# A change to a kernel

A Trainium2 kernel in raw Bass. Each change is traced through the code before it is run; then its result is given, and at the end why.

## The inputs

From the reference program:

~~~python
D_MODEL = 2048
BATCH = 1
SEQ = 256
DEPTH = 2
MIX = D_MODEL
D_MLA = MIX // 2
D_CONV = MIX - D_MLA
N_HEADS = 8
NOPE_DIM = 128
ROPE_DIM = 64
V_DIM = D_MLA // N_HEADS
QK_DIM = NOPE_DIM + ROPE_DIM
Q_LORA = 512
KV_LORA = 256
ROPE_THETA = 10000.0
Q_BLOCK = 128
CONV_K = 31
IN_COLS = Q_LORA + KV_LORA + ROPE_DIM + D_MLA + 2 * D_CONV + D_CONV
EPS = 1e-6
DEPTH_2 = 1
GRID_W = 64
D_MIX = D_MODEL
NH_A = 4
DH_A = D_MIX // 2 // NH_A
W_A = NH_A * DH_A
NH_B = 8
DH_B = (D_MIX - W_A) // NH_B
W_B = NH_B * DH_B
CHUNK = 64
WIN_ROWS_MAX = 8
WIN_COLS = 16
D_FF = ((8 * D_MODEL // 3 + 255) // 256) * 256
CONV_W = 3
N_MOD = 6
N_GATES = 4 * NH_A
IN_SIZES = (W_A, W_A, W_A, W_A, N_GATES, W_B, W_B, W_B)
IN_COLS_2 = sum(IN_SIZES)
IN_SPLITS = tuple(int(s) for s in np.cumsum(IN_SIZES)[:-1])
_drawn_inputs = setup_inputs
def setup_inputs(seed=0):
    out = dict(first_inputs(seed))
    for name, value in second_inputs(seed + 1).items():
        if name != "x":
            out[name + "_2"] = value
    return out
def setup_inputs(seed=0):
    import zlib
    import numpy as np
    out = dict(_drawn_inputs(seed))
    spreads = {}
    factors = {'ada_b': 2.794,
     'q_lat_g': 8.0,
     'kv_lat_g': 3.987,
     'q_norm_g': 8.0,
     'k_norm_g': 8.0,
     'glu_b': 8.0,
     'dw_b': 5.653,
     'conv_ln_g': 3.042,
     'conv_ln_b': 8.0,
     'b_pw': 5.612,
     'g_norm1_2': 8.0,
     'g_head_a_2': 45.2,
     'rpb_2': 8.0,
     'g_norm2_2': 8.0,
     'conv_b_2': 23.698,
     'g_final_2': 8.595}
    for name, (base, spread) in spreads.items():
        noise = np.random.default_rng([zlib.crc32(name.encode()), seed]).standard_normal(out[name].shape)
        drawn = base * np.exp(spread * noise) if base else spread * noise
        out[name] = __import__('jax').numpy.asarray(drawn.astype(out[name].dtype))
    for name, factor in factors.items():
        out[name] = (out[name] * factor).astype(out[name].dtype)
    return out
~~~

## The kernel

This version passes the check below. Parts that the changes do not touch are left out, as marked.

~~~python
from contextlib import ExitStack
import math
import concourse.bass as bass
from concourse import mybir
F32 = mybir.dt.float32
F32R = mybir.dt.float32r
I32 = mybir.dt.int32
ALU = mybir.AluOpType
ACT = mybir.ActivationFunctionType
AX_X = mybir.AxisListType.X
P = 128
T = 256
TT = T // P
DM = 2048
KT = DM // P
LAYERS = 2
NH = 8
NOPE, ROPE, QLORA, KVLORA = 128, 64, 512, 256
QK = NOPE + ROPE
HALF = ROPE // 2
DC = 1024
CT = DC // P
TAPS = 31
NHA, DHA = 4, 256
DFF = 5632
FT = DFF // P
# ... lines 27 to 31 left out
CB = 256
UK = 4
UNIT = UK * CB
WB = 512
RAW, PARTS = 8, 4
GROUP = 2048
AC = 1024
CB2 = GROUP // AC
AU = DM * CB2 // P
AC_T = AC // P
ASLOTS = 4
FSLOTS = 8
# ... lines 44 to 49 stand in the diff
STAGES = NH + 5
GAP_MOD = {1: 4, 2: 7, 3: 10}
GAP_FIRST = 6
ZEROED_EARLY = (2,)
ZEROED_POOL = (5, 11)
# ... lines 55 to 62 left out
class Product:
    def __init__(self, name, weights, blocks, cols, units, body, kind, hi, lo, col, ada=None, early=False, last_early=False,
                 by_pool=False):
        self.name, self.weights, self.blocks, self.cols = name, weights, blocks, cols
        self.native, self.unsplit = lo is None, 0
        self.units, self.body, self.kind, self.hi, self.lo = units, body, kind, hi, lo
        self.col, self.ada = col, ada
        self.early, self.last_early, self.by_pool = early, last_early, by_pool
        self.u0 = self.b0 = 0
    def unit(self, i, k, u):
        per = self.body * len(self.units)
        fixed = self.u0 + k * len(self.units) + u
        return i * per + fixed, fixed
def program(nc, a, out):
    ctx = ExitStack()
    base = -(-nc.sbuf_base // 32) * 32
    with ctx:
        def at(name, kb, shape, dt=F32):
            return nc.alloc_sbuf_tensor_at(name, shape, dt, offset=base + int(kb * 1024))
# ... lines 82 to 91 left out
        q_tok = at("q_tok", 80, [P, TT, NH, QK])
        k_tok = at("k_tok", 92, [P, TT, NH, QK])
        v_tok = at("v_tok", 104, [P, TT, DC])
        k_sq = at("k_sq", 80, [P, TT * NH, QK])
        probT = at("probT", 96, [P, 2, TT, T])
        m_hi = at("m_hi", 96, [P, CT, T], F32R)
        m_lo = at("m_lo", 104, [P, CT, T], F32R)
        ident = at("ident", 112, [P, P])
        ones_and_halves = at("ones_and_halves", 112.5, [P, P + CB2])
        ones, halves_of = ones_and_halves[:, 0:P], ones_and_halves[:, P:P + CB2]
        par = at("par", 113 + 32 / 1024, [P, 568])
# ... lines 103 to 124 left out
        g_qk = at("g_qk", W0 + 26, [P, LAYERS, 2, ROPE])
        rope_tab = at("rope_tab", W0 + 27, [P, 2, 4, TT, HALF])
        dwT = at("dwT", W0 + 29, [P, LAYERS, CT, TAPS])
        cosT = at("cosT", W0 + 31, [P, TT, HALF])
        sinT = at("sinT", W0 + 31.25, [P, TT, HALF])
        krope = at("krope", W0 + 31.5, [P, TT, ROPE])
# ... lines 131 to 136 stand in the diff
        sq3 = at("sq3", W0 + 28, [P, 3, 2, T])
        sq_of = {1: sq12, 2: sq12, 3: sq3}
        kropeT = at("kropeT", W1 + 8, [ROPE, T])
        UW = TAPS - 1 + T
        u_pad = at("u_pad", W1 + 16, [P, CT, UW])
        ropet = at("ropet", W1 + 16, [P, 4, TT, NH, HALF])
        logit = at("logit", W1 + 16, [P, HEADS_AHEAD, TT, T])
        par_rows = at("par_rows", W1 + 16, [P, 5, P])
        c_raw = at("c_raw", W1 + 20, [P, 2, AU])
        W2 = W1 + 16 + CT * UW * 4 / 1024
        lat = at("lat", W2, [P, 6, T])
        lat_sq = at("lat_sq", W1, [P, 6, T])
        dw_rows = at("dw_rows", W2, [TAPS, LAYERS, DC])
        qnT = at("qnT", W2, [P, NH, T])
        knT = at("knT", W2 + 8, [P, NH, T])
        qrT = at("qrT", W2 + 16, [P, NH, T])
        krT = at("krT", W2 + 24, [P, NH, T])
        k_ropet = at("k_ropet", W1 + 16, [P, 4, TT, HALF])
        q_sq = at("q_sq", W1 + 21, [P, 2 * TT, QK])
        ln_sq = at("ln_sq", W2 + 12, [P, CT, T])
        sig = at("sig", W2 + 24, [P, 2, T])
        conv = at("conv", W2 + 24, [P, CT, T])
# ... lines 159 to 162 left out
        qaT = at("qaT", B1, [P, CT, T])
        qbT = at("qbT", B1 + 8, [P, NH, T])
        kbT = at("kbT", B1 + 16, [P, NH, T])
        vb_tok = at("vb_tok", B1 + 24, [P, TT, DC])
# ... lines 167 to 170 left out
        hA = at("hA", B1 + 16, [P, CT, T])
        kaT = at("kaT", B1 + 24, [P, CT, T])
        va_tok = at("va_tok", B1 + 32, [P, TT, DC])
        oaT = at("oaT", B1 + 40, [P, CT, T])
        hA_sq = at("hA_sq", B1 + 48, [P, 2, T])
        hstd = at("hstd", B1 + 50, [P, 2, T])
        hA_hi = at("hA_hi", B1 + 52, [P, CT, T], F32R)
        hA_lo = at("hA_lo", B1 + 16, [P, CT, T], F32R)
# ... lines 179 to 196 left out
        x_rows = at("x_rows", 80, [P, TT, DM])
        y_rows = at("y_rows", 64, [P, TT, DM])
        gate_row = at("gate_row", 96, [P, DM])
        final_row = at("final_row", 104, [P, DM])
# ... lines 201 to 205 left out
        gate_dram = nc.dram_tensor("gate_dram", [DM], F32).ap()
# ... lines 207 to 211 left out
        w_split = sem("w_split")
# ... lines 213 to 249 left out
        qk_ready = sem("qk_ready")
# ... lines 251 to 259 left out
        mix_ready = sem("mix_ready")
# ... lines 261 to 294 left out
        y_last = sem("y_last")
        full = [(k, UK) for k in range(0, KT, UK)]
        prods = []
        def product(*args, **kw):
            g = Product(*args, **kw)
            if prods:
                g.u0 = prods[-1].u0 + prods[-1].blocks * len(prods[-1].units)
                g.b0 = prods[-1].b0 + prods[-1].blocks
                g.unsplit = prods[-1].unsplit + prods[-1].native * prods[-1].blocks * len(prods[-1].units)
            prods.append(g)
            return g
        def plain(start):
            return lambda i, k, B: start + (i * B + k) * CB
        O_ROPE, O_GATE = QLORA + KVLORA, QLORA + KVLORA + ROPE
        O_U, O_CG = O_GATE + DC, O_GATE + 3 * DC
        G = {}
        for l in range(LAYERS):
            wi = a["w_in"][l]
            G["lat", l] = product("lat", wi, 3, CB, full, 3, "a", h_hi, h_lo, plain(0), ada=(2 + 3 * l, 0, 1))
            G["krope", l] = product("krope", wi, 1, ROPE, full, 1, "s", h_hi, h_lo, plain(O_ROPE), ada=(2 + 3 * l, 12, 1))
            G["ua", l] = product("ua", wi, 4, CB, full, 2, "a", h_hi, h_lo,
                                 lambda i, k, B: O_U + i * CB + (1 - k) * DC, ada=(2 + 3 * l, 16, 1))
            G["ub", l] = product("ub", wi, 4, CB, full, 2, "a", h_hi, h_lo,
                                 lambda i, k, B: O_U + 2 * CB + i * CB + (1 - k) * DC, ada=(3 + 3 * l, 0, 1))
            G["gate", l] = product("gate", wi, 4, CB, full, 4, "a", h_hi, h_lo, plain(O_GATE), by_pool=True)
            G["cgate", l] = product("cgate", wi, 4, CB, full, 4, "a", h_hi, h_lo, plain(O_CG), by_pool=True)
            G["kv", l] = product("kv", a["w_kv_up"][l], 8, CB, [(0, 2)], 8, "b", lat[:, 4:6, :], None, plain(0))
            G["q", l] = product("q", a["w_q_up"][l], 4, 2 * QK, [(0, 2), (2, 2)], 4, "b",
                                lat[:, 0:4, :], None, lambda i, k, B: (i * B + k) * 2 * QK,
# ... lines 324 to 332 stand in the diff
        O_KA, O_VA, O_OA, O_G = DC, 2 * DC, 3 * DC, 4 * DC
        O_QB = O_G + 4 * NHA
        G["qb"] = product("qb", w2, 4, CB, full, 2, "a", h_hi, h_lo, plain(O_QB))
        G["kb"] = product("kb", w2, 4, CB, full, 2, "a", h_hi, h_lo, plain(O_QB + DC), ada=(8, 0, 1))
        G["vb"] = product("vb", w2, 4, CB, full, 2, "b", h_hi, h_lo, plain(O_QB + 2 * DC), ada=(8, 16, 1))
        G["qa"] = product("qa", w2, 4, CB, full, 4, "a", h_hi, h_lo, plain(0))
        G["ka"] = product("ka", w2, 4, CB, full, 2, "a", h_hi, h_lo, plain(O_KA), ada=(9, 0, 1))
        G["va"] = product("va", w2, 4, CB, full, 2, "b", h_hi, h_lo, plain(O_VA), ada=(9, 16, 1))
        G["oa"] = product("oa", w2, 4, CB, full, 2, "a", h_hi, h_lo, plain(O_OA), ada=(10, 0, 1))
        G["mg"] = product("mg", w2, 1, 4 * NHA, full, 1, "s", h_hi, h_lo, plain(O_G))
        G["out2b"] = product("out2b", a["w_out_2"][0, DC:2 * DC], 8, CB, full[0:2], 8, "a", qbT, None, plain(0),
                             ada=(10, 16, 1))
        G["out2a"] = product("out2a", a["w_out_2"][0, 0:DC], 8, CB, full[0:2], 4, "a", hA_hi, hA_lo,
                             plain(0), last_early=True)
        G["upa"] = product("upa", a["w_up_2"][0], 2 * UP_FIRST, CB, full, 2, "a", h_hi, h_lo,
                           lambda i, k, B: i * CB + (1 - k) * DFF, ada=(11, 0, 0.5), early=True)
        G["upb"] = product("upb", a["w_up_2"][0], FT - 2 * UP_FIRST, CB, full, 2, "a", h_hi, h_lo,
                           lambda i, k, B: UP_FIRST * CB + i * CB + (1 - k) * DFF, early=True)
        G["down"] = product("down", a["w_down_2"][0], DM // WB, WB, [(k, 2) for k in range(0, FT, 2)], DM // WB, "b",
                            G_hi, G_lo, lambda i, k, B: (i * B + k) * WB)
        after = {id(g): n for g, n in zip(prods, prods[1:] + [None])}
        PA, PB, PC = 236, 348, 476
        PQ = PC + 2 * FT
# ... lines 356 to 362 left out
        for l in range(LAYERS):
# ... lines 364 to 374 left out
        X_TR, PAR_TR, KR_TR, QK_TR, Y_TR = 0, 8, [11, 28], [12, 29], 45
        par_sources = []
        for l in range(LAYERS):
# ... lines 378 to 381 left out
        par_sources.append([a["conv_w_2"][0, 1], a["conv_w_2"][0, 2]]
                           + [a[n][l, 0:NOPE] for l in range(LAYERS) for n in ("q_norm_g", "k_norm_g")])
        n_const = sum(len(v) for v in par_sources) + 3 * LAYERS + 2
# ... lines 385 to 432 left out
        def wait_out(e, g):
            for p in range(2):
                e.wait_ge(g_free[p], 2 * ((g.b0 + g.blocks + 1 - p) // 2))
# ... lines 436 to 444 left out
        def tile_of(t, i, k, q, B, first=0):
            return t[:, bass.ds(i * (2 * B) + (2 * k + q + first), 1), :].rearrange("p a b -> p (a b)")
        def col_of(t, i, k, q, B, first):
            return t[:, bass.ds(i * (2 * B) + (2 * k + q + first), 1)]
# ... lines 449 to 465 left out
        def _(sp):
# ... lines 467 to 469 left out
            def ada_load(n, m, fixed):
                slot = fixed % ASLOTS
                src = rows_of(n)[:, :, bass.ds(m, 1), :]
                sp.dma_start((ada_late if n == 11 else ada_raw)[:, slot:slot + 1, :], src).then_inc(ada_loaded[slot], 16)
            def load(g, i, k, before=None, _=None, __=None):
                if g is G["upa"] and before[0] is not g:
                    sp.wait_ge(hA_ready, NHA)
                for u, (k0, nk) in enumerate(g.units):
# ... lines 478 to 480 left out
                    src = g.weights.rearrange("(k p) n -> p k n", p=P)[
                        :, k0:k0 + nk, bass.ds(g.col(i, k, g.body), g.cols)]
                    dst = w_raw[:, fixed % RAW, 0:nk * g.cols].rearrange("p (k n) -> p k n", k=nk)
                    sp.dma_start(dst, src).then_inc(w_loaded[fixed % RAW], 16)
                    for m, j, row, f, _ in ada_pieces(before, u, len(g.units)):
                        if before[0] is G["upa"]:
                            wait_full(sp, G["out2a"], 1, G["out2a"].body - 1)
# ... lines 488 to 494 left out
            load(prods[0], 0, 0)
            for g in prods:
                ahead(sp, g, load, none)
            early = DM - WB
            for t in range(TT):
                sp.wait_ge(y_last, t + 1)
                sp.dma_start(out[0, t * P:(t + 1) * P, early:DM], y_rows[:, t, early:DM]).then_inc(stored, 16)
# ... lines 502 to 505 left out
        def _(pool):
# ... lines 507 to 511 left out
            pool.memset(ident[:], 0.0).then_inc(ident_zero, 1)
            pool.wait_ge(ident_zero, 1)
            pool.affine_select(out=ident[:], in_=ident[:], compare_op=ALU.not_equal, fill=1.0, base=0,
# ... lines 515 to 522 left out
            def split_low(g):
                pool.wait_ge(w_split, g.unit(0, 0, 0)[0] - g.unsplit)
                for k in range(g.blocks):
                    for u, (k0, nk) in enumerate(g.units):
                        n, fixed = g.unit(0, k, u)
                        sz = nk * g.cols
                        pool.wait_ge(w_hi_done, n + 1 - g.unsplit)
                        pool.tensor_tensor(w_lo[:, fixed % PARTS, 0:sz], w_raw[:, fixed % RAW, 0:sz],
                                           w_hi[:, fixed % PARTS, 0:sz].bitcast(F32), ALU.subtract).then_inc(w_split, 1)
            pool.wait_ge(mask_done, 1)
            for l in range(LAYERS):
                split_low(G["gate", l])
                split_low(G["cgate", l])
                wait_out(pool, G["pw", l])
# ... lines 537 to 542 stand in the diff
            wait_out(pool, G["outm", LAYERS - 1])
            link(pool.memset(lower[:], 0.0))
            for t in range(TT):
                ins = pool.affine_select(out=lower[:, t, :], in_=lower[:, t, :], compare_op=ALU.is_ge,
                                         fill=FAR, base=-P * t, pattern=[[1, T]], channel_multiplier=-1)
# ... lines 548 to 556 left out
            for r in range(ROWS):
                g0 = GRID * (r % 2)
                for h in range(NH):
                    src = bass.AP(rpb_pad.tensor, (h * (2 * WIN_ROWS - 1) + WIN_ROWS - 1 - r) * PAD,
# ... lines 561 to 592 left out
        def _(act):
# ... lines 594 to 598 left out
            for n, v in enumerate((a["c"], a["c_2"])):
                act.dma_start(c_raw[:, n, :], v[0].rearrange("(k j) -> k j", j=AU).unsqueeze(1).to_broadcast(
                    [DM // AU, CB2, AU])).then_inc(c_loaded, 16)
# ... lines 602 to 610 left out
            for l in range(LAYERS):
                act.dma_start(dw_rows[:, l, :], a["dw_w"][l]).then_inc(const_loaded, 16)
                for s, v in enumerate((a["q_norm_g"], a["k_norm_g"])):
                    act.dma_start(g_qk[:, l, s, :], v[l, NOPE:QK].partition_broadcast(P)).then_inc(const_loaded, 16)
# ... lines 615 to 617 left out
            def tr_copy(n, dst, gain=1.0):
                act.wait_ge(tr_ready, n + 1)
                sz = 1
                for d in dst.shape[1:]:
                    sz *= d
                src = ring3[n % 3][0:dst.shape[0], 0:sz]
                if len(dst.shape) == 3:
                    src = src.rearrange("p (a b) -> p a b", b=dst.shape[2])
                act.activation(dst, src, ACT.Copy, scale=gain).then_inc(tr_read, 1)
# ... lines 627 to 643 left out
            def halves(g, dst, func, bias_of=None, view=lambda x: x, beside=None):
                def finish(i, k):
                    wait_full(act, g, i, k)
                    for q in range(2):
                        kw = {} if bias_of is None else {"bias": bias_of(i, k, q)}
                        freed(act.activation(dst(i, k, q), view(half(g, k, q)), func, **kw), g, k)
                ahead(act, g, prep, finish, beside)
            def narrow(g, dst):
                def finish(i, k):
                    wait_full(act, g, i, k)
                    for q in range(2):
                        cols = slice(q * P, (q + 1) * P)
                        freed(act.activation(dst[:, cols], half(g, k, 0)[:, cols], ACT.Copy), g, k)
# ... lines 657 to 673 left out
            def squares(g, r):
                def finish(i, k):
                    if k == 0 and isinstance(i, int):
# ... lines 677 to 700 left out
            def split_hi(src, hi):
                act.activation(hi, src, ACT.Copy).then_inc(mix_hi_done, 1)
            for b in range(8):
                tr_copy(X_TR + b, xT[:, 2 * b:2 * b + 2, :])
            norm_root(0, scr)
            tr_copy(PAR_TR, par[:, 0:PB])
            tr_copy(PAR_TR + 1, par[:, PB:PB + 220])
            tr_copy(PAR_TR + 2, dwT[:].rearrange("p l c k -> p (l c k)"))
# ... lines 709 to 711 left out
            prep(prods[0], 0, 0)
            for l in range(LAYERS):
# ... lines 714 to 720 left out
                def gate_of_u(i, k, g, l=l, p0=p0):
# ... lines 722 to 725 left out
                    for q in range(2):
                        ins = act.activation(sig[:, q, :], half(g, k, q), ACT.Sigmoid,
                                             bias=par[:, bass.ds(i * 2 + p0 + 78 + q + (4 if g is G["ub", l] else 0), 1)])
                        freed(ins, g, k)
                ahead(act, G["ua", l], prep, lambda i, k: gate_of_u(i, k, G["ua", l]))
                tr_copy(KR_TR[l], krope[:])
# ... lines 732 to 737 left out
                halves(G["cgate", l], lambda i, k, q: cgate[:, 2 * k + q, :], ACT.Silu)
                g = G["kv", l]
                def kv_out(i, k, g=g):
                    wait_full(act, g, i, k)
                    for q in range(2):
                        src = half(g, k, q)
                        act.activation(k_sq[:, q * NH + k, 0:NOPE], src[:, 0:NOPE], ACT.Square, accum_out=ss[:, 0, q * NH + k:q * NH + k + 1])
                        act.activation(k_tok[:, q, k, 0:NOPE], src[:, 0:NOPE], ACT.Copy)
                        freed(act.activation(v_tok[:, q, k * P:(k + 1) * P], src[:, NOPE:2 * NOPE], ACT.Copy), g, k)
                ahead(act, g, prep, kv_out)
                for t in range(TT):
                    ins = act.activation(k_sq[:, t, NOPE:QK], krope[:, t, :], ACT.Square, accum_out=ss_rope[:, t:t + 1])
# ... lines 750 to 752 left out
                def qk_root(s):
                    act.activation(ss[:, s, :], ss[:, s, :], ACT.Sqrt, scale=1.0 / QK,
                                   bias=eps_t[:]).then_inc(qk_std, 1)
                def channel_norm(_, n, l=l, p0=p0):
                    if n == VAR_STEP + 1:
                        stat_wait(act, f"var{l}")
                        act.activation(rstd[:, 0, :], stat[:, 0:T], ACT.Sqrt, scale=1.0 / DC,
                                       bias=eps_t[:]).then_inc(stat_read, 1)
                    if n == VAR_STEP + 3:
                        for c in range(CT):
                            if c % 4 == 0:
                                act.wait_ge(ln_scaled, 2 * l + c // 4 + 1)
                            act.activation(conv[:, c, :], conv[:, c, :], ACT.Silu, scale=par[:, p0 + 94 + c:p0 + 95 + c],
                                           bias=par[:, p0 + 102 + c:p0 + 103 + c]).then_inc(un_ready, 1)
# ... lines 767 to 769 left out
                act.activation(k_tok[:, :, :, NOPE:QK], krope[:].unsqueeze(2).to_broadcast([P, TT, NH, ROPE]),
                               ACT.Copy).then_inc(k_rope_out, 1)
                g = G["q", l]
                def q_out(i, k, g=g, l=l):
# ... lines 774 to 776 left out
                    for q in range(2):
                        src = half(g, k, q)
                        for j in range(2):
                            n = q * NH + 2 * k + j
                            ins = act.activation(q_sq[:, 2 * q + j, :], src[:, j * QK:(j + 1) * QK], ACT.Square,
                                                 accum_out=ss[:, 1, n:n + 1])
                        if q:
                            ins.then_inc(q_squared, 1)
                        freed(act.activation(q_tok[:, q, 2 * k:2 * k + 2, :], src.rearrange("p (h d) -> p h d", h=2),
                                             ACT.Copy), g, k)
                ahead(act, g, prep, q_out, channel_norm)
                act.wait_ge(q_squared, g.body * (l + 1))
# ... lines 789 to 798 stand in the diff
                    if s >= STAGES:
                        act.wait_ge(o_read, NH * (l + 1))
                        j = 4 * (s - STAGES)
                        if j < CT:
                            split_hi(gate[:, j:j + 4, :], m_hi[:, j:j + 4, :])
                ahead(act, G["outca", l], prep, none, attend_and_split)
                ahead(act, G["outcb", l], prep, none, lambda _, s: attend_and_split(_, s + HALF_STEPS))
                squares(G["outm", l], l + 1)
# ... lines 807 to 810 left out
            halves(G["vb"], lambda i, k, q: vb_tok[:, q, bass.ds(i * (2 * CB) + k * CB, CB)], ACT.Copy)
            attend = attention(2, logit2, probT2)
            halves(G["qa"], lambda i, k, q: tile_of(qaT, i, k, q, 4), ACT.Copy, beside=attend)
            act.wait_ge(o_read, NH * 3)
            halves(G["ka"], lambda i, k, q: tile_of(kaT, i, k, q, 2), ACT.Copy)
            halves(G["va"], lambda i, k, q: va_tok[:, q, bass.ds(i * (2 * CB) + k * CB, CB)], ACT.Copy)
# ... lines 817 to 855 left out
            def head_high(h):
                act.wait_ge(hA_ready, h + 1)
                split_hi(hA[:, 2 * h:2 * h + 2, :], hA_hi[:, 2 * h:2 * h + 2, :])
# ... lines 859 to 862 left out
            squares(G["out2a"], 3)
            norm(3, scr2, 9)
            def glu_act(i, k, g, i0):
                for q in range(2):
                    if k == 0:
                        wait_read(act, g, i, 0, q)
                        act.activation(glu[:, q, :], glu[:, q, :], ACT.Gelu,
                                       bias=par[:, bass.ds(i * 2 + 2 * i0 + PB + 40 + q, 1)]).then_inc(glu_out, 1)
# ... lines 871 to 875 left out
            def rows_in(_, v):
                b = v - ROWS_FIRST - 2
                if 0 <= b < 8:
                    tr_copy(Y_TR + b, x_rows[:, b // 4, WB * (b % 4):WB * (b % 4) + WB])
# ... lines 880 to 887 left out
            act.activation(rsums[:, 0, :], sums[:, 0, :], ACT.Sqrt, scale=1.0 / DM, bias=eps_t[:]).then_inc(row_root, 1)
            act.wait_ge(row_scale, 1)
            for t in range(TT):
                act.activation(y_rows[:, t, 0:DM - WB], y_rows[:, t, 0:DM - WB], ACT.Copy,
                               scale=negmax[:, 0, t:t + 1]).then_inc(y_scaled, 1)
        @block.vector
        def _(dve):
# ... lines 895 to 902 left out
            def ada_add(n, j, m, fixed, rounds):
# ... lines 904 to 906 left out
                dve.scalar_tensor_tensor(out=acc, in0=(ada_late if n == 11 else ada_raw)[:, slot, :],
                                         scalar=c_act[:, 0 if n < 6 else 1, bass.ds(m, 1)],
                                         in1=acc, op0=ALU.mult, op1=ALU.add).then_inc(ada_used, 1)
            def mod_out(n):
                stat_wait(dve, f"mod{n}")
                b = groups[n][2]
                ins = dve.tensor_tensor(by_half(mod[:, n, :]), summed_halves(stat), by_half(par[:, b:b + KT]), ALU.add)
# ... lines 914 to 922 left out
                    dve.scalar_tensor_tensor(out=acc, in0=first_slot(slot)[:, 0, :], scalar=c_act[:, 0, j:j + 1],
                                             in1=acc, op0=ALU.mult, op1=ALU.add).then_inc(ada_used, 1)
            def prep(g, i, k, before=None, beside=None, done=None):
                for u, (k0, nk) in enumerate(g.units):
                    n, fixed = g.unit(i, k, u)
                    if done is not None and u == min(len(g.units), PARTS) - 1 - before[0].last_early > 0:
                        done()
                    if not g.native and not g.by_pool:
                        dve.wait_ge(w_hi_done, n + 1 - g.unsplit)
                        sz = nk * g.cols
                        dve.tensor_tensor(w_lo[:, fixed % PARTS, 0:sz], w_raw[:, fixed % RAW, 0:sz],
                                          w_hi[:, fixed % PARTS, 0:sz].bitcast(F32), ALU.subtract).then_inc(w_split, 1)
                    for piece in ada_pieces(before, u, len(g.units)):
                        ada_add(*piece)
                    if beside is not None:
                        for v in units_beside(before, u, len(g.units)):
# ... lines 939 to 951 left out
            def norm(r, buf, gain, scale, shift):
                if r:
                    norm_root(r)
                if r in GAP_MOD:
                    dve.wait_ge(gap_summed, r)
                    b = groups[GAP_MOD[r]][2]
                    link(dve.tensor_tensor(by_half(mod[:, GAP_MOD[r], :]), summed_halves(bankO), by_half(par[:, b:b + KT]), ALU.add))
                if scale is not None:
                    link(dve.scalar_tensor_tensor(out=gainA[:], in0=mod[:, scale, :], scalar=1.0,
                                                  in1=par[:, gain:gain + KT], op0=ALU.add, op1=ALU.mult))
                    per_tile = gainA[:]
                else:
                    per_tile = par[:, gain:gain + KT]
# ... lines 965 to 1003 left out
            def split_lo(src, hi, lo):
                splits[0] += 1
                dve.wait_ge(mix_hi_done, splits[0])
                dve.tensor_tensor(lo, src, hi.bitcast(F32), ALU.subtract).then_inc(mix_ready, 1)
# ... lines 1008 to 1012 left out
            def is_last(g, i, k):
                return isinstance(i, int) and i == g.blocks // g.body - 1 and k == g.body - 1
# ... lines 1015 to 1036 left out
            dve.reduce_sum(halves_of, ident[:].rearrange("p (k c) -> p c k", c=CB2), AX_X).then_inc(halves_done, 1)
# ... lines 1038 to 1061 left out
            prep(prods[0], 0, 0)
            for l in range(LAYERS):
# ... lines 1064 to 1068 left out
                def value_of_u(i, k, g, l=l, p0=p0):
# ... lines 1070 to 1074 left out
                    for q in range(2):
                        dst = u_pad[:, bass.ds(i * 2 + q + first, 1), TAPS - 1:UW].rearrange("p a b -> p (a b)")
                        ins = dve.scalar_tensor_tensor(out=dst, in0=half(g, k, q),
                                                       scalar=par[:, bass.ds(i * 2 + p0 + 70 + q + first, 1)],
# ... lines 1079 to 1083 left out
                for j in range(6):
                    ins = dve.scalar_tensor_tensor(out=lat[:, j, :], in0=lat[:, j, :], scalar=par[:, p0 + 64 + j:p0 + 65 + j],
# ... lines 1086 to 1088 left out
                def convolve(steps, l=l, p0=p0):
                    for n in steps:
                        pair, k = divmod(n, TAPS)
                        for c in range(2):
# ... lines 1093 to 1096 left out
                            if k == 0:
                                ins = dve.tensor_scalar(acc, src, w, par[:, p0 + 86 + ch:p0 + 87 + ch], ALU.mult, ALU.add)
                            else:
                                dve.wait_ge(conv_tap, CT * TAPS * l + 2 * (n - 1) + c + 1)
# ... lines 1101 to 1105 left out
                conv_steps, split = CT // 2 * TAPS, 2 * len(full) * 4
                through(G["gate", l], none, lambda _, v: convolve(range(2 * v, 2 * v + 2)))
                mod_out(3 * l + 2)
                through(G["cgate", l], none, lambda _, v: convolve(range(split + 6 * v, min(split + 6 * v + 6, conv_steps))))
                through(G["kv", l])
                stat_wait(dve, f"mean{l}")
                dve.wait_ge(conv_tap, CT * TAPS * (l + 1))
                mean = stat[:, 0:T].unsqueeze(1).to_broadcast([P, CT, T])
                dve.scalar_tensor_tensor(out=conv[:], in0=mean, scalar=-1.0 / DC, in1=conv[:], op0=ALU.mult,
# ... lines 1115 to 1128 left out
                def k_rotate(l=l):
                    dve.wait_ge(qk_squared, l + 1)
                    rotate(krope[:, :, 0:HALF], krope[:, :, HALF:ROPE], [rope_tab[:, 1, j] for j in range(4)],
# ... lines 1132 to 1135 left out
                def k_scale(l=l):
# ... lines 1137 to 1139 left out
                    for t in range(TT):
                        for h in range(NH):
                            ins = dve.tensor_scalar(k_tok[:, t, h, :], k_tok[:, t, h, :],
                                                    ss[:, 0, t * NH + h:t * NH + h + 1], None, ALU.mult)
                    ins.then_inc(qk_ready, 1)
                def q_rotate(l=l):
                    wait_out(dve, G["q", l])
                    dve.wait_ge(q_squared, G["q", l].body * (l + 1))
                    rotate(q_tok[:, :, :, NOPE:NOPE + HALF], q_tok[:, :, :, NOPE + HALF:QK],
                           [rope_tab[:, 0, j].unsqueeze(2).to_broadcast([P, TT, NH, HALF]) for j in range(4)],
                           [ropet[:, j] for j in range(4)]).then_inc(qk_ready, 1)
                def q_root(l=l):
                    dve.wait_ge(qk_std, 2 * l + 2)
                    link(dve.reciprocal(ss[:, 1, :], ss[:, 1, :]))
                    link(dve.tensor_scalar(ss[:, 1, :], ss[:, 1, :], QK ** -0.5, None, ALU.mult))
# ... lines 1155 to 1165 left out
                g = G["pw", l]
                def pw_out(i, k, g=g, p0=p0):
                    wait_full(dve, g, i, k)
                    for q in range(2):
                        c = 2 * k + q
                        freed(dve.scalar_tensor_tensor(out=cgate[:, c, :], in0=half(g, k, q),
                                                       scalar=par[:, p0 + 110 + c:p0 + 111 + c], in1=cgate[:, c, :],
                                                       op0=ALU.add, op1=ALU.mult), g, k)
                    if k == 0:
                        q_rotate()
# ... lines 1176 to 1181 stand in the diff
                                   lambda h, o: dve.tensor_tensor(gate[:, h, :], o, gate[:, h, :], ALU.mult))
                def attend_and_split(_, s, attend=attend):
                    attend(0, s)
                    j = 4 * (s - STAGES - 1)
                    if 0 <= j < CT:
                        split_lo(gate[:, j:j + 4, :], m_hi[:, j:j + 4, :], m_lo[:, j:j + 4, :])
                through(G["outca", l], residual(G["outca", l], 3 * l + 2), attend_and_split)
                through(G["outcb", l], residual(G["outcb", l], 3 * l + 2, DM // 2 // P),
                        lambda _, s: attend_and_split(_, s + HALF_STEPS))
                mod_out(3 * l + 3)
                through(G["outm", l], residual(G["outm", l], 3 * l + 2, r=l + 1), squares_before_last(G["outm", l], l + 1))
# ... lines 1193 to 1199 left out
            attend = attention(2, logit2, lambda h: [(slice(0, TT), P ** -0.5)], lambda h: bias[:, :, h].rearrange("p t r c -> p t (r c)"),
                               lambda h, o: dve.tensor_copy(flip(qbT[:, h, :])[:, :, ::-1], flip(o)))
            def attend_and_sum(_, s, attend=attend):
                attend(_, s)
# ... lines 1204 to 1238 left out
            def head_output(n):
# ... lines 1240 to 1248 left out
                dst = hA[:, 2 * h:2 * h + 2, :] if d == 0 else htmp[:]
                dve.tensor_tensor(dst, pairT(bankO[:]), inv, ALU.mult).then_inc(num_read, 1)
# ... lines 1251 to 1274 left out
            def head_norm(h):
                dve.wait_ge(stat_read, USE[f"hA{h}"] + 1)
                link(dve.reciprocal(hstd[:, h % 2, :], hstd[:, h % 2, :]))
                for c in (2 * h, 2 * h + 1):
                    ins = dve.scalar_tensor_tensor(out=hA[:, c, :], in0=hA[:, c, :], scalar=par[:, PB + c:PB + c + 1],
# ... lines 1280 to 1283 left out
            def head_low(h):
                split_lo(hA[:, 2 * h:2 * h + 2, :], hA_hi[:, 2 * h:2 * h + 2, :], hA_lo[:, 2 * h:2 * h + 2, :])
# ... lines 1286 to 1291 left out
            through(G["out2a"], residual(G["out2a"], 8, r=3), squares_before_last(G["out2a"], 3))
            norm(3, scr2, PB + 8, 10, 9)
            def glu_dve(i, k, g, i0):
                wait_full(dve, g, i, k)
                for q in range(2):
                    if k == 0:
                        src, acc = half(g, k, q), glu[:, q, :]
                        w = [par[:, bass.ds(i * 2 + 2 * i0 + first + q, 1)] for first in (PB + 84, PC, PC + FT)]
# ... lines 1300 to 1351 left out
        def _(pe):
            def multiply(g, beside=None, ready=None, by_tile=False):
                def step(i, k):
                    b = g.b0 + k
                    if b >= 2:
                        pe.wait_ge(g_free[b % 2], i * g.body + 2 * (b // 2))
                    for u, (k0, nk) in enumerate(g.units):
                        n, fixed = g.unit(i, k, u)
                        tiles = by_tile and k == 0
                        if ready is not None and k == 0 and not by_tile:
                            pe.wait_ge(ready[0], ready[1](k0 + nk))
                        if g.native:
                            wait_loaded(pe, g, i, k, u)
                            slots = [w_raw[:, fixed % RAW]]
                        else:
                            pe.wait_ge(w_split, n + 1 - g.unsplit)
                            slots = [w_hi[:, fixed % PARTS], w_lo[:, fixed % PARTS]]
                        ws = [w[:, 0:nk * g.cols].rearrange("p (k n) -> p k n", k=nk) for w in slots]
                        qs, ts = range(1 if g.kind == "s" else 2), range(nk)
                        order = [(q, t) for t in ts for q in qs] if tiles else [(q, t) for q in qs for t in ts]
                        for q, t in order:
                            if tiles and q == 0:
                                pe.wait_ge(ready[0], ready[1](k0 + t + 1))
                            kt = k0 + t
                            if g.kind == "s":
                                pick = lambda w, x: (w[:, t, :], x[:, kt, :])
                            elif g.kind == "a":
                                pick = lambda w, x: (w[:, t, q * P:(q + 1) * P], x[:, kt, :])
                            else:
                                pick = lambda w, x: (x[:, kt, q * P:(q + 1) * P], w[:, t, :])
                            parts = [(ws[0], g.hi)] if g.native else [(ws[0], g.hi), (ws[0], g.lo), (ws[1], g.hi)]
                            for j, (w, x) in enumerate(parts):
                                left, right = pick(w, x)
                                last = pe.matmul(half(g, k, q), left, right, start=(kt == 0 and j == 0),
                                                 stop=(u == len(g.units) - 1 and t == nk - 1 and j == len(parts) - 1))
                        last.then_inc(w_used, 1)
                        if beside is not None:
                            beside(i, k * len(g.units) + u)
                bodies(pe, g, step)
# ... lines 1391 to 1435 left out
            def attention(at_, scores, v_of, lg, pt, skip=False):
                def stage(_, s):
# ... lines 1438 to 1453 left out
                    if 0 <= h < NH:
# ... lines 1455 to 1458 left out
                        for kt in range(TT):
                            for t in range(kt if skip else 0, TT):
                                last = pe.transpose(bankT[:, kt * T + t * P:kt * T + (t + 1) * P],
                                                    lg[:, n % HEADS_AHEAD, t, kt * P:(kt + 1) * P], ident[:])
# ... lines 1463 to 1467 left out
            for b in range(8):
                dst = tr_bank(X_TR + b)
                for j in range(2):
                    for t in range(TT):
                        kt = 2 * b + j
                        last = pe.transpose(dst[:, j * T + t * P:j * T + (t + 1) * P], x_tok[:, t, kt * P:(kt + 1) * P], ident[:])
# ... lines 1474 to 1476 left out
            for b, ss_ in enumerate(((0, 1, 2), (3, 4))):
                dst = tr_bank(PAR_TR + b)
                c = 0
                for s in ss_:
                    n = sum(v.shape[0] for v in par_sources[s]) // P
                    last = pe.transpose(dst[:, c:c + n], par_rows[0:n, s, :], ident[0:n, 0:n])
                    c += n
                last.then_inc(tr_ready, 1)
            dst = tr_bank(PAR_TR + 2)
            for l in range(LAYERS):
                for c in range(CT):
                    j = (l * CT + c) * TAPS
                    last = pe.matmul(dst[:, j:j + TAPS], dw_rows[:, l, c * P:(c + 1) * P], ident[0:TAPS, 0:TAPS],
# ... lines 1490 to 1494 left out
            for l in range(LAYERS):
                if l:
                    norm(l)
                multiply(G["lat", l], ready=(h_ready, lambda t: KT * l + t), by_tile=True)
                multiply(G["krope", l])
                multiply(G["ua", l])
                wait_out(pe, G["krope", l])
                dst = tr_bank(KR_TR[l])
                for t in range(TT):
                    last = pe.transpose(dst[:, t * ROPE:(t + 1) * ROPE], kropeT[:, t * P:(t + 1) * P], ident[0:ROPE, 0:ROPE])
# ... lines 1505 to 1511 left out
                multiply(G["ub", l])
                reduce_mod(3 * l + 2)
                multiply(G["gate", l])
                def mean(pair, l=l):
                    if pair == 0:
                        stat_write(pe, f"mean{l}")
                    pe.wait_ge(conv_tap, CT * TAPS * l + 2 * TAPS * (pair + 1))
                    for c in (2 * pair, 2 * pair + 1):
                        last = pe.matmul(stat[:, 0:T], ones[:], conv[:, c, :], start=(c == 0), stop=(c == CT - 1))
                    if pair == CT // 2 - 1:
                        last.then_inc(stat_ready, 1)
                multiply(G["cgate", l], lambda _, n: mean(MEAN_STEPS.index(n)) if n in MEAN_STEPS else None)
                pe.wait_ge(lat_ready, l + 1)
                multiply(G["kv", l])
                def variance(_, n):
                    if n == LAST_MEAN_STEP:
                        mean(CT // 2 - 1)
                    if n == VAR_STEP:
                        pe.wait_ge(ln_squared, l + 1)
                        summed(f"var{l}", [ln_sq[:, c, :] for c in range(CT)])
                multiply(G["q", l], variance)
# ... lines 1533 to 1546 stand in the diff
                    for t in range(TT):
                        keys = (t + 1) * P
                        o = bankS[:, t * T:t * T + keys]
                        pe.matmul(o, qnT[:, h, t * P:(t + 1) * P], knT[:, h, 0:keys], start=True, stop=False)
                        last = pe.matmul(o, qrT[:, h, t * P:(t + 1) * P], krT[:, h, 0:keys],
                                         start=False, stop=True)
                    return last
# ... lines 1554 to 1563 stand in the diff
            multiply(G["vb"])
            wait_out(pe, G["vb"])
            def scores2(h):
                for t in range(TT):
                    last = pe.matmul(bankS[:, t * T:(t + 1) * T], qbT[:, h, t * P:(t + 1) * P], kbT[:, h, :],
                                     start=True, stop=True)
                return last
            attend = attention(2, scores2, lambda h, kt: vb_tok[:, kt, h * P:(h + 1) * P], logit2, probT2)
            def attend_and_sum(_, s, attend=attend):
                attend(_, s)
                if s == MOD_STEP:
                    reduce_mod(8)
            multiply(G["qa"], attend_and_sum)
            multiply(G["ka"])
            multiply(G["va"])
            multiply(G["oa"])
            multiply(G["mg"])
# ... lines 1581 to 1584 left out
            def mlstm(_, s):
                if s == 0:
                    for kind, dst in enumerate((bankT, bankS)):
                        for d in range(2):
                            c = 2 * NHA * d + NHA * kind
                            last = pe.matmul(dst[0:NHA, d * T:(d + 1) * T], ident[0:4 * NHA, c:c + NHA], g_T[:],
                                             start=True, stop=True)
                    last.then_inc(rows_ready, 1)
                elif s == MLSTM_FIRST:
# ... lines 1594 to 1596 left out
                    for d in range(2):
                        for t in range(TT):
                            j = (d * TT + t) * NHA
                            last = pe.matmul(stat[:, j:j + NHA], i_row[:, d, t * P:(t + 1) * P], ident[0:NHA, 0:NHA],
# ... lines 1601 to 1629 left out
                                c = h * DHA + j * P
                                last = pe.matmul(bankO[:, j * T:(j + 1) * T], va_tok[:, t, c:c + P], wts[:, d, t, :],
                                                 start=(t == 0), stop=(t == TT - 1))
                        last.then_inc(num_ready, 1)
            wait_out(pe, G["mg"])
# ... lines 1635 to 1641 stand in the diff
            multiply(G["upb"])
            pe.wait_ge(G_ready, FT)
            def rows_out(_, v):
                b = v - len(G["down"].units) - ROWS_FIRST
                if 0 <= b < 8:
                    dst = tr_bank(Y_TR + b)
                    for j in range(4):
                        kt = 4 * (b % 4) + j
                        last = pe.transpose(dst[:, j * P:(j + 1) * P], xT[:, kt, (b // 4) * P:(b // 4 + 1) * P], ident[:])
                    last.then_inc(tr_ready, 1)
            multiply(G["down"], rows_out)
_INS = ["x", "c", "positions", "ada_w", "ada_b", "norm_g", "w_in", "q_lat_g", "w_q_up", "kv_lat_g", "w_kv_up",
        "q_norm_g", "k_norm_g", "glu_b", "dw_w", "dw_b", "conv_ln_g", "conv_ln_b", "w_pw", "b_pw", "w_out",
        "c_2", "w_ada_2", "b_ada_2", "g_norm1_2", "w_in_2", "b_gates_2", "g_head_a_2", "rpb_2", "w_out_2",
        "g_norm2_2", "w_up_2", "conv_w_2", "conv_b_2", "w_down_2", "g_final_2"]
def kernel(**inputs):
# ... lines 1658 to 1662 left out
    arrays["in_inv_freq"] = (1.0 / (np.float32(ROPE_THETA) ** (np.arange(0, ROPE, 2, dtype=np.float32) / np.float32(ROPE)))).astype(np.float32)
    a = {n[3:]: nc.dram_tensor(n, v.shape, mybir.dt.from_np(v.dtype), kind="ExternalInput").ap()
         for n, v in arrays.items()}
    out = nc.dram_tensor("out_0", (1, T, DM), F32, kind="ExternalOutput").ap()
# ... lines 1667 to 1669 left out
~~~

## The check

Each version is built for the chip and then run in the instruction-level simulator with its race detector on. The run must end, and the outputs must be finite and agree with the reference within bounds. A version can fail by a data race, a semaphore race, a deadlock, NaN or inf, wrong values, a read of memory that it has not written, or a refusal by the build. The simulator fills memory that was never written with NaN and refuses most reads of bytes that still belong to an earlier tile.

## Change 1, to the kernel above

~~~diff
--- before.py
+++ after.py
@@ -44,6 +44,7 @@
 PAD = 2 * GRID - 1
 HEADS_AHEAD = 4
 MLSTM_FIRST = 3
+CG_STEPS = (8, 11)
 MEAN_STEPS = (2, 8, 13)
 LAST_MEAN_STEP = 1
 VAR_STEP = 3
@@ -131,6 +132,8 @@
         W1 = W0 + 32
         mixsrc = at("mixsrc", W1, [P, KT, T])
         gate, cgate = mixsrc[:, 0:CT, :], mixsrc[:, CT:KT, :]
+        cg_lo = at("cg_lo", W1 + 8, [P, CT, T], F32R)
+        cg_hi = at("cg_hi", 80, [P, CT, T], F32R)
         scr = at("scr", W1, [P, KT, T])
         x_tok = at("x_tok", W1, [P, TT, DM])
         sq12 = at("sq12", W1 + 16, [P, 3, 2, T])
@@ -324,9 +327,9 @@
                                 ada=(3 + 3 * l, 16, 1))
             G["pw", l] = product("pw", a["w_pw"][l], 4, CB, full[0:2], 4, "a", conv, None, plain(0),
                                  ada=(3 + 3 * l, 24, 1))
-            G["outca", l] = product("outca", a["w_out"][l, DC:2 * DC], 4, CB, full[0:2], 4, "a", cgate, None, plain(0),
+            G["outca", l] = product("outca", a["w_out"][l, DC:2 * DC], 4, CB, full[0:2], 4, "a", cg_hi, cg_lo, plain(0), by_pool=True,
                                     ada=(4 + 3 * l, 0, 2))
-            G["outcb", l] = product("outcb", a["w_out"][l, DC:2 * DC], 4, CB, full[0:2], 4, "a", cgate, None, plain(DM // 2),
+            G["outcb", l] = product("outcb", a["w_out"][l, DC:2 * DC], 4, CB, full[0:2], 4, "a", cg_hi, cg_lo, plain(DM // 2), by_pool=True,
                                     ada=(4 + 3 * l, 16, 2))
             G["outm", l] = product("outm", a["w_out"][l, 0:DC], 8, CB, full[0:2], 4, "a", m_hi, m_lo, plain(0), last_early=True)
         w2 = a["w_in_2"][0]
@@ -537,6 +540,8 @@
                 link(pool.memset(qrT[ROPE:P], 0.0))
                 pool.memset(krT[ROPE:P], 0.0).then_inc(rope_padded, 1)
                 pool.wait_ge(rope_padded, l + 1)
+                split_low(G["outca", l])
+                split_low(G["outcb", l])
                 if l + 1 < LAYERS:
                     pool.wait_ge(gap_summed, l + 1)
                     pool.memset(acc_of(GAP_MOD[l + 1] + 1)[:], 0.0).then_inc(ada_zeroed, 1)
@@ -789,10 +794,15 @@
                 qk_root(1)
                 ahead(act, G["pw", l], prep, none)
                 for b in range(16):
-                    dst = (qnT, knT, qrT, krT)[b // 4]
-                    c = PQ + 2 * l + b // 4
-                    tr_copy(QK_TR[l] + b, dst[0:(P, ROPE)[b // 8], 2 * (b % 4):2 * (b % 4) + 2, :],
-                            par[:, c:c + 1] if b < 8 else 1.0)
+                    x, rope = b // 8, b // 4 % 2
+                    dst = ((qnT, qrT), (knT, krT))[x][rope]
+                    c = PQ + 2 * l + x
+                    tr_copy(QK_TR[l] + b, dst[0:(P, ROPE)[rope], 2 * (b % 4):2 * (b % 4) + 2, :],
+                            1.0 if rope else par[:, c:c + 1])
+                    if b in CG_STEPS:
+                        wait_out(act, G["pw", l])
+                        j = 4 * CG_STEPS.index(b)
+                        split_hi(cgate[:, j:j + 4, :], cg_hi[:, j:j + 4, :])
                 attend = attention(l, logit, probT)
                 def attend_and_split(_, s, l=l, attend=attend):
                     attend(0, s)
@@ -1176,6 +1186,8 @@
                     if k == 1:
                         q_root()
                 through(g, pw_out)
+                for j in (0, 4):
+                    split_lo(cgate[:, j:j + 4, :], cg_hi[:, j:j + 4, :], cg_lo[:, j:j + 4, :])
                 dve.wait_ge(mask_done, 1)
                 attend = attention(l, logit, lambda h: [(slice(t, t + 1), ss[:, 1, t * NH + h:t * NH + h + 1]) for t in range(TT)],
                                    lambda h: causal[:],
@@ -1533,14 +1545,14 @@
                 multiply(G["pw", l], ready=(un_ready, lambda t: CT * l + t))
                 wait_out(pe, G["q", l])
                 for b in range(16):
-                    if b in (4, 8):
-                        pe.wait_ge(qk_ready, 2 * l + b // 4)
+                    if b == 4:
+                        pe.wait_ge(qk_ready, 2 * l + 2)
                     dst = tr_bank(QK_TR[l] + b)
-                    c0, c1 = ((0, NOPE), (NOPE, QK))[b // 8]
+                    c0, c1 = ((0, NOPE), (NOPE, QK))[b // 4 % 2]
                     for j in range(2):
                         for t in range(TT):
                             last = pe.transpose(dst[0:c1 - c0, j * T + t * P:j * T + (t + 1) * P],
-                                                (q_tok, k_tok)[b // 4 % 2][:, t, 2 * (b % 4) + j, c0:c1], ident[:])
+                                                (q_tok, k_tok)[b // 8][:, t, 2 * (b % 4) + j, c0:c1], ident[:])
                     last.then_inc(tr_ready, 1)
                 pe.wait_ge(tr_read, QK_TR[l] + 16)
                 def scores(h):
@@ -1554,10 +1566,10 @@
                 wait_out(pe, G["pw", l])
                 pe.wait_ge(rope_padded, l + 1)
                 attend = attention(l, scores, lambda h, kt: v_tok[:, kt, h * P:(h + 1) * P], logit, probT, skip=True)
-                multiply(G["outca", l], attend)
+                multiply(G["outca", l], attend, ready=(mix_ready, lambda t: 4 * l + t // 4))
                 reduce_mod(3 * l + 3)
                 multiply(G["outcb", l], lambda _, s: attend(_, s + HALF_STEPS))
-                multiply(G["outm", l], ready=(mix_ready, lambda t: 2 * l + t // 4))
+                multiply(G["outm", l], ready=(mix_ready, lambda t: 4 * l + 2 + t // 4))
             norm(2)
             multiply(G["qb"], ready=(h_ready, lambda t: KT * 2 + t), by_tile=True)
             multiply(G["kb"])
@@ -1635,7 +1647,7 @@
             pe.wait_ge(o_read, NH * 3)
             multiply(G["out2b"], mlstm)
             head_sum(NHA - 1)
-            multiply(G["out2a"], ready=(mix_ready, lambda t: 2 * LAYERS + t // 2))
+            multiply(G["out2a"], ready=(mix_ready, lambda t: 4 * LAYERS + t // 2))
             norm(3)
             multiply(G["upa"], ready=(h_ready, lambda t: KT * 3 + t), by_tile=True)
             reduce_mod(11)
~~~

### Trace

1. Hunks in order.
 - `CG_STEPS = (8, 11)`, a constant.
 - `cg_lo` at W1+8 and `cg_hi` at 80, each [P, 8, 256] F32R, 8 KiB.
 - `outca`/`outcb`: x operand becomes `cg_hi, cg_lo`, `by_pool=True`. They stop being native, so `unsplit`, `w_hi_done`, `w_split`, `w_hi`, `w_lo` are touched.
 - Pool: `split_low` of both after `rope_padded`.
 - ACT: copy order of QK transposes changes, and two `split_hi` calls increment `mix_hi_done`.
 - DVE: two `split_lo` calls increment `mix_ready`.
 - PE: transpose order, one `qk_ready` wait, and `mix_ready` thresholds for `outca`, `outm`, `out2a`.

2. Does `cg_lo` fit where it is put? `mixsrc` is 16 KiB at W1, and `cgate` is its second half, W1+8 to W1+16. `cg_lo` is exactly `cgate`, element for element. `split_lo` computes `lo = src - hi` in place, after `dve.wait_ge(mix_hi_done, splits[0])`, so ACT's read of the same four tiles has finished. ACT's second split reads tiles 4 to 7, disjoint from the first DVE write. No clash.

3. Does `cg_hi` (80 to 88) hit live data? `q_tok` is 2*8*192*4 = 12 KiB, 80 to 92. The new PE order reads `(q_tok, k_tok)[b // 8]`, so q is read in b = 0..7. ACT writes `cg_hi` tiles 0..3 after `tr_copy` b = 8, which waits `tr_ready >= QK_TR+9`; PE matmuls complete in program order, so transposes 0..7 are over. `q_rotate` on DVE precedes transposes 4..7 through `qk_ready`. `k_sq` shares 80 too, but its writes are earlier, during `kv`. `k_tok` starts at 92 and `probT`/`m_hi` at 96. Part of the address map is left out; among printed buffers this is clean.

4. Is each transposed tile ready? b = 0..3 read q NOPE, covered by `wait_out(pe, G["q", l])`. At b = 4, q ROPE needs `q_rotate`. The two printed increments per layer are `k_scale` and `q_rotate`, so 2l+2 needs both and also covers k at b = 8..15. The gain column for b = 0 is PQ+2l with q, for b = 8 PQ+2l+1 with k, matching the order of `par_sources`; destinations qnT, qrT, knT, krT agree. Values stay right.

5. Mix counters. ACT per layer: cgate 0, cgate 4, gate 0, gate 4. DVE has the same order, so `splits` matches. `outca` has t = 4, 8: waits 4l+1, 4l+2. `outm`: 4l+3, 4l+4. `out2a` with LAYERS = 2: 8+2, 8+4, matching the four head splits. `outcb` follows `outca` on PE. These close.

6. Can this hang? ACT at b = 8 waits `wait_out(act, G["pw", l])`; those frees come from `pw_out` on DVE, which needs PE's pw blocks, issued before the transposes, and, through `q_rotate` and `q_root`, ACT's increments, made before its transpose copies. DVE then waits for `mix_hi_done`, which ACT gives with PE at the transposes. Pool needs pw out and `w_hi_done`; ACT prepares `outca` block 0 during `ahead(act, G["pw", l], ...)`. Pool's `gap_summed` wait now follows both splits, and printed PE code reaches that sum later. No cycle in the printed lines.

7. The w_split counter has two producers. DVE does it in `prep` for products without `by_pool`; Pool does it in `split_low`. Handover DVE to Pool is guarded: `pool.wait_ge(w_split, g.unit(0, 0, 0)[0] - g.unsplit)`. What guards Pool to DVE? Before the change, Pool's `cgate` was followed by native `kv`, `q`, `pw`, `outca`, `outcb`, and PE had used all of `cgate` long before DVE reached `outm`. Now `outcb` (Pool) is immediately followed by `outm` (DVE).

8. Run that boundary. Let N be outm's first split number, taken after `unsplit`. `outcb` has 4 blocks of 2 units: N-8..N-1. The last block is N-2, N-1. DVE's `through` of `outcb` at k = 3 calls `prep(outm, 0, 0, before=(outcb, ..3))`. In it, `done()`, if one is passed, is called at u == min(2, 4)-1-0 = 1, not at u = 0. So at u = 0 DVE runs `dve.wait_ge(w_hi_done, N+1)`, subtracts, and increments `w_split`, before the residual of block 3 waits for PE.

9. Has DVE learned by another road that Pool finished N-2 and N-1? Its last residual was block 2, units N-4 and N-3, so it knows of Pool up to N-3. The attention work beside the units has reached v = 5, which PE issues after unit N-3; v = 6 comes after this subtraction in `prep`. Its stage waits are partly left out, but PE cannot have issued stage 6 except after unit 6 = N-2, and DVE has not entered that stage.

10. Does `w_hi_done >= N+1` help? That is ACT's count. ACT writes w_hi for N-2, N-1, N in order; slot N%4 was last used by N-4, so slot reuse needs only PE's use of N-4. ACT's `prep` lines are left out, so a stricter wait cannot be excluded, but four `PARTS` slots require no more. Pool waits for `w_hi_done` and is never waited for here.

11. Consequence: `w_split` stands at N-2 after units up to N-3. Pool's N-2 and DVE's N are both free to finish next. PE waits `w_split >= N-1` before reading `w_lo` of unit N-2. DVE's increment for N can satisfy it while Pool is still writing that slot. The same holds for the wait of unit N-1. Pool's two-input subtraction is slower than DVE's by the Trainium skill's GPSIMD reference, so a lag is plausible. This occurs in both layers. A data race on `w_lo` would be its effect, but the ambiguous wait is the fault itself.

12. Other transitions: `outca` start after `cgate` is Pool after Pool; layer 1's `lat` follows DVE's `outm`; `gate` has the guard of step 7. The only open handover is `outcb` to `outm`.

13. Operand rules: ACT and DVE write SBUF F32R, as with `m_hi`/`m_lo`; Pool touches SBUF only. Nothing for the build to refuse.

14. Weighing: the buffers, thresholds and transposes hold. The unguarded Pool to DVE handover on `w_split` lets different increments meet PE's wait. The forecast is a semaphore race; the remaining doubt is a stricter wait in ACT's unseen prep.

Verdict before the run: it fails with a semaphore race (chance of passing: 14 in 100).

### Result

The version failed with a semaphore race.

~~~text
SemaphoreRace: DVE (I-6708) increments semaphore 119:w_split from 96 to 97 and is not ordered after PE (I-12395)'s wait for it >= 95, which can be met by Pool (I-2344) (incremented it to 95) and also by this update: on hardware the wait may pass after either.
~~~

## Trying a fix

Steps 8 and 11 found it. With 80 splits through `cgate` and 16 in the `outc` pair, `outm` starts at N = 96: DVE's 96 to 97 is its unit 0, PE's >= 95 belongs to `outcb` unit 94, and Pool's increment to 95 is that unit's. DVE must first wait for 96.

~~~diff
--- before.py
+++ after.py
@@ -940,4 +940,6 @@
                     if not g.native and not g.by_pool:
                         dve.wait_ge(w_hi_done, n + 1 - g.unsplit)
+                        if u == 0 and before is not None and before[0].by_pool:
+                            dve.wait_ge(w_split, n - g.unsplit)
                         sz = nk * g.cols
                         dve.tensor_tensor(w_lo[:, fixed % PARTS, 0:sz], w_raw[:, fixed % RAW, 0:sz],
~~~

In both layers DVE's first `outm` increment is now ordered after all of Pool's `outcb` increments, so PE's waits count only Pool's. The new wait should not deadlock: `w_hi_done` at N + 1 already gives Pool everything its printed split loop needs. It rests on `before[0]` being `outcb` there, as step 8 reads it. A fault in layer 1 or in left-out lines could still show, but the printed counts close, so a pass is likely. Chance of passing: 82 in 100.

The patched version passed the check.

The run shows that the race goes once DVE's first `outm` subtraction waits for Pool's share of `w_split`; it passed in the simulator, and the patched version was not run on a chip. The patch cures the fault. It gives up the overlap of that subtraction with Pool's last `outcb` ones. The forecast took `before[0]` to be `outcb` from step 8. The lines that set it are left out, but the pass agrees with it: were it a product without `by_pool`, the wait would not be there and the race would stand. The printed products show no other handover to mend.

## Why change 1 failed

The deciding rule concerns a wait for at least a count: an increment that the wait did not count is safe if it is ordered after the wait, or after the increments that the wait counted. DVE's first `outm` increment was ordered after neither.

In the earlier kernel `outca` and `outcb` were native, and their blocks stood between Pool's `cgate` and DVE's `outm`.

A chip can be harmed: engines are unsynchronised except through semaphores, so PE could read a `w_lo` slot Pool has not finished. The result names the race alone; it shows no wrong value.

The trace in hindsight. The forecast was right, and steps 8 and 11 decided it. Step 10 rested on ACT's left-out `prep` lines; the message settles that no stricter wait there orders DVE behind Pool. Step 9 rested partly on left-out attention stages, settled the same way. The address map in step 3 and the deadlock question in step 6 also leaned on unseen lines; the patched version keeps the change's edits there, ran to its end and passed. Step 3 is also inexact in placing `k_sq`'s writes during `kv`: its rope columns are written after that `ahead` call, though still earlier in ACT's order than `cg_hi`. Layer 1's repetition of the race is not named by the message, only likely.

To carry over. When a change hands a product's increments of a shared counting semaphore to another engine, check both handovers. For each wait that the next producer's first increment could meet without being counted, that increment must be ordered after the wait or after the increments that the wait counted. Waiting for the previous producer's final count is one way to get this; a wait on a third engine's counter gives it only if that count is itself ordered after one of the two.
